# A change to a kernel

A Trainium2 kernel in raw Bass. Each change is traced through the code before it is run; then its result is given, and at the end why.

## The inputs

From the reference program:

~~~python
D_MODEL = 1024
BATCH = 1
SEQ = 256
DEPTH = 2
DEC_BATCH = 1
DEC_SEQ = 64
PAST_LEN = 512
CHUNK = 64
QBLOCK = 128
HEAD_DIM = 64
GROUP_WIDTH = D_MODEL // 4
N_GH = GROUP_WIDTH // HEAD_DIM
RMS_EPS = 1e-6
ROPE_THETA = 10000.0
LRU_WIDTH = GROUP_WIDTH
LRU_BLOCKS = N_GH
LRU_BLOCK = LRU_WIDTH // LRU_BLOCKS
CONV_W = 4
LRU_C = 8.0
MLA_HEADS = N_GH
MLA_Q_RANK = GROUP_WIDTH
MLA_KV_RANK = GROUP_WIDTH // 2
MLA_NOPE = HEAD_DIM
MLA_ROPE = HEAD_DIM // 2
MLA_V = HEAD_DIM
RET_HEADS = N_GH
RET_DK = HEAD_DIM
RET_DV = HEAD_DIM
MLSTM_HEADS = N_GH
MLSTM_DK = HEAD_DIM
MLSTM_DV = HEAD_DIM
FFN_HIDDEN = -(-8 * D_MODEL // (3 * 256)) * 256
IN_SIZES = (LRU_WIDTH, LRU_WIDTH,
            MLA_Q_RANK, MLA_KV_RANK, MLA_ROPE,
            RET_HEADS * RET_DK, RET_HEADS * RET_DK, RET_HEADS * RET_DV, RET_HEADS * RET_DV,
            MLSTM_HEADS * MLSTM_DK, MLSTM_HEADS * MLSTM_DK, MLSTM_HEADS * MLSTM_DV, MLSTM_HEADS * MLSTM_DV,
            2 * MLSTM_HEADS)
~~~

The reference program's inputs, by name, type and shape:

~~~text
x_prompt: float32 [1, 256, 1024]
x_sample: float32 [1, 64, 1024]
cache_mla_ckv: float32 [2, 1, 512, 128]
cache_mla_krope: float32 [2, 1, 512, 32]
state_lru_h: float32 [2, 1, 256]
state_lru_conv: float32 [2, 1, 3, 256]
state_ret: float32 [2, 1, 4, 64, 64]
state_mlstm_C: float32 [2, 1, 4, 64, 64]
state_mlstm_n: float32 [2, 1, 4, 64]
state_mlstm_m: float32 [2, 1, 4]
norm_mix: float32 [2, 1024]
w_in: float32 [2, 1024, 2984]
lru_conv_w: float32 [2, 4, 256]
lru_conv_b: float32 [2, 256]
lru_wa: float32 [2, 4, 64, 64]
lru_ba: float32 [2, 256]
lru_wx: float32 [2, 4, 64, 64]
lru_bx: float32 [2, 256]
lru_lambda: float32 [2, 256]
mla_q_norm: float32 [2, 256]
mla_wq_b: float32 [2, 256, 384]
mla_qn_norm: float32 [2, 64]
mla_qr_norm: float32 [2, 32]
mla_kv_norm: float32 [2, 128]
mla_kr_norm: float32 [2, 32]
mla_wkv_b: float32 [2, 128, 512]
mla_kn_norm: float32 [2, 64]
mlstm_b_if: float32 [2, 8]
out_norm: float32 [2, 1024]
w_out: float32 [2, 1024, 1024]
norm_ffn: float32 [2, 1024]
w_gu: float32 [2, 1024, 5632]
w_down: float32 [2, 2816, 1024]
~~~

## The kernel

This version passes the check below. Parts that the changes do not touch are left out, as marked.

~~~python
from contextlib import ExitStack
import numpy as np
import concourse.bass as bass
from concourse import mybir
ALU = mybir.AluOpType
ACT = mybir.ActivationFunctionType
AX = mybir.AxisListType
F32 = mybir.dt.float32
P = 128
D = 1024
KT = D // P
SEQ, DEC, PAST = 256, 64, 512
# ... lines 13 to 17 left out
H, HD = 4, 64
# ... lines 19 to 49 left out
def constants():
# ... lines 51 to 74 left out
    put("negmask", np.where(ok, 0.0, NEG))
# ... lines 76 to 159 left out
def build(nc, I, O):
    with ExitStack() as ctx:
# ... lines 162 to 164 left out
        def sem(name):
            if name not in sems:
                sems[name] = ctx.enter_context(nc.semaphore(name))
            return sems[name]
# ... lines 169 to 171 left out
        def C(name, rows=P):
            a, n = cat[name]
            return cst[0:rows, a:a + n]
        ident = C("ident")
# ... lines 176 to 232 left out
        r2b = [view(bstart + (1280 + h * T if h < 3 else 2560), T) for h in range(H)]
# ... lines 234 to 248 left out
        work = sb("work", [P, WORK])
# ... lines 250 to 264 left out
        dmx = part(512)
# ... lines 266 to 307 left out
        before = {}
# ... lines 309 to 336 left out
        def need(eng, name, l, n, k=None):
            assert per.setdefault(name, n) == n, name
            eng.wait_ge(sem(name), l * n + (n if k is None else k))
        def stepper(eng, chain):
            def step(ins, name=None, bank_read=None):
                if bank_read is not None:
                    use, l = bank_read
                    k = banks[use][0]
                    ins.then_inc(read[k], 1)
                    eng.wait_ge(read[k], l * nfill[k] + order[use])
                    return
                k = name or chain
                made[k] = made.get(k, 0) + 1
                ins.then_inc(sem(k), 1)
                eng.wait_ge(sem(k), made[k])
# ... lines 352 to 367 left out
        SMALL = []
# ... lines 369 to 386 left out
        GAINS, ROWLOADS, SMALL, CIN = SMALL[0], SMALL[1:], [], []
# ... lines 388 to 408 left out
        NTABLES = 16 * (len(SMALL[5::2]) + 1)
# ... lines 410 to 483 left out
        def _(pool):
# ... lines 485 to 489 left out
                if i < MSLOTS:
                    wait_filled(pool, "co3", l)
                else:
                    wait_used(pool, MIX_CHUNKS[i - MSLOTS], l)
                if i == 1:
                    need(pool, "h_sums", l, 4)
                wait_chunk(pool, name, l)
                a11, a12, a21, a22 = w[:, :, 0, 0, :], w[:, :, 1, 0, :], w[:, :, 0, 1, :], w[:, :, 1, 1, :]
                tt = nc.gpsimd.tensor_tensor
                step(tt(s3, a11, a21, ALU.subtract))
                step(tt(a21, a21, a22, ALU.add))
                step(tt(s2, a21, a11, ALU.subtract))
                step(tt(s4, a12, s2, ALU.subtract), "mixed")
            for n, t in enumerate((rows[:, :], cin[:, :, :, :, :], ct[:, :, :, :], wa[:, :, :, :], wx[:, :, :, :])):
                nc.gpsimd.memset(t, 0.0).then_inc(sem("cleared_small"), 1)
            nout = [0]
            def out(dst, src):
                nout[0] += 1
                pool.dma_start(dst, src, allow_slow_non_contiguous=True).then_inc(sem("out_done"), 16)
            def out_wait(mark):
                pool.wait_ge(sem("out_done"), 16 * mark)
            def load_latents(l):
                pool.dma_start(pckv[:, :, :], I["cache_mla_ckv"][l, 0].rearrange("(a p) c -> p a c", p=P)).then_inc(
                    sem("latents_loaded"), 16)
                pool.dma_start(wqb[:, :, :], I["mla_wq_b"][l].rearrange("(k p) n -> p k n", p=P)).then_inc(
                    sem("latents_loaded"), 16)
                pool.dma_start(wkvb[:, :], I["mla_wkv_b"][l]).then_inc(sem("latents_loaded"), 16)
            for l in range(DEPTH):
                if l == 0:
                    for n in range(2):
                        pool.wait_ge(sem("squared"), 2 * n + 2)
                        step(nc.gpsimd.tensor_tensor(hT[:, 2 * n, 0:T], hT[:, 2 * n, 0:T], hT[:, 2 * n + 1, 0:T], ALU.add),
                             "sq_pairs")
                    wait_chunk(pool, "ql", 0)
                    load_latents(0)
                    pool.wait_ge(sem("cleared_small"), 5)
                    for cdst, csrc in CIN:
                        pool.dma_start(cdst, csrc, allow_slow_non_contiguous=True).then_inc(sem("cin_loaded"), 16)
                    c1 = cat["negmask"][0]
                    pool.dma_start(cst[:, 2 * P:c1], I["consts"][:, 2 * P:c1]).then_inc(sem("consts_loaded"), 16)
                    for cdst, csrc in SMALL[0:4]:
                        pool.dma_start(cdst, csrc, allow_slow_non_contiguous=True).then_inc(sem("consts_loaded"), 16)
                    for cdst, csrc in SMALL[5::2]:
                        pool.dma_start(cdst, csrc, allow_slow_non_contiguous=True).then_inc(sem("tables_loaded"), 16)
                    pool.dma_start(cst[:, c1:], I["consts"][:, c1:]).then_inc(sem("tables_loaded"), 16)
                need(pool, "ckv_new", l, 1)
                out(O["p_ckv"][l, 0].rearrange("(t p) c -> p t c", p=P), ckvn[:, 0:2, :])
                out(O["s_ckv"][l, 0], ckvn[0:DEC, 2, :])
                need(pool, "krope_new", l, 1)
                out(O["p_krope"][l, 0].rearrange("(t p) c -> p t c", p=P), krr[:, 0:2, :])
                out(O["s_krope"][l, 0], krr[0:DEC, 2, :])
                need(pool, "m_rows", l, 1)
                pool.wait_ge(sem("tables_loaded"), NTABLES + 32 * l)
                for h in range(H):
                    arrived = sem("tables_loaded") if h < 2 else sem("latents_loaded")
                    pool.dma_start(r2b[h], r2[h:h + 1, :].unsqueeze(1).broadcast_to([1, P, T])).then_inc(arrived, 16)
                out(O["p_mm"][l].rearrange("b h -> h b"), mro[:, SEQ - 1:SEQ])
                out(O["s_mm"][l].rearrange("b h -> h b"), mro[:, T - 1:T])
                need(pool, "q_ready", l, 1)
                both, first = slice(QD, QD + 2), slice(QD, QD + 1)
                for x, n, masked, val in ((kT, KTILES * P, 64, NEG), (qT, TP, 0, 1.0)):
                    step(nc.gpsimd.memset(x[both, 0:n], 0.0))
                    step(nc.gpsimd.memset(x[both, P + masked:P + masked + 64], val))
                    step(nc.gpsimd.memset(x[first, P + masked:P + masked + 64], 0.0))
                    step(nc.gpsimd.memset(x[first, masked:masked + 64], val))
                pool.wait_ge(sem("out_done"), 16 * nout[0])
                now_made(pool, "b_out")
                def rotate(n):
                    p = n % 2
                    t2 = dmx[:, 0:T]
                    need(pool, "raw_c", l, 4, n + 1)
                    for q in range(4):
                        to, of = slice(32 * q, 32 * q + 32), slice(32 * (q ^ 1), 32 * (q ^ 1) + 32)
                        step(nc.gpsimd.tensor_copy(t2[to], raws[n][of]))
                    step(nc.gpsimd.tensor_tensor(t2, t2, C("sin_f"), ALU.mult))
                    step(nc.gpsimd.tensor_tensor(raws[n], raws[n], C("cos_f"), ALU.mult))
                    if n < 2:
                        for a in range(2):
                            rs = slice(a * HD, (a + 1) * HD)
                            step(nc.gpsimd.tensor_tensor(qh[rs, 2 * p + a, :], raws[n][rs], t2[rs], ALU.add),
# ... lines 570 to 575 stand in the diff
                            pool.wait_ge(sem("tables_loaded"), NTABLES)
                        need(pool, "decay_d", l, H)
                        wait_filled(pool, f"ds{H - 1}", l)
# ... lines 579 to 584 stand in the diff
                                out(O[pre + "_mC"][l, 0, h], sst[0:HD, h % 2, s, :])
                                out(O[pre + "_mn"][l, :, h, :], sst[HD:HD + 1, h % 2, s, :])
                            else:
                                out(O[pre + "_ret"][l, 0, h], sst[0:HD, h % 2, s, :])
                        pool.wait_ge(sem("out_done"), 16 * nout[0])
                        now_made(pool, "state_out")
                need(pool, "lru_x_in", l, 1)
                for s, (pre, e) in enumerate((("p", SEQ), ("s", 323))):
                    for k in range(2):
                        out(O[pre + "_lru_conv"][l, 0, :, k * P:(k + 1) * P].rearrange("j p -> p j"),
                            xpad[:, k, e:e + 3])
                need(pool, "lru_scanned", l, 1)
                for s, (pre, e) in enumerate((("p", SEQ - 1), ("s", AW - 1))):
                    for k in range(2):
                        out(O[pre + "_lru_h"][l, :, k * P:(k + 1) * P].rearrange("b p -> p b"),
                            ah[:, k, e:e + 1])
                pool.wait_ge(sem("out_done"), 16 * nout[0])
                now_made(pool, "a_out")
                if l + 1 < DEPTH:
                    wait_filled(pool, "kv2", l)
                    load_latents(l + 1)
                for i in range(MIXES):
                    mix_weights(l, i)
                if l + 1 < DEPTH:
                    wait_filled(pool, f"yc{NQ - 1}", l)
                    for t, val in ((qh[HD:P, 0::2, :], 0.0), (qh[0:HD, 1::2, :], 0.0), (kf[:, :, T:TP], 0.0),
                                   (wt[:, :, T:576], 0.0), (qg[:, :, DEC:P], 0.0), (vaug[:, :, :, HD:HD + 1], 1.0)):
                        step(nc.gpsimd.memset(t, val), "recleared")
            pool.wait_ge(sem("out_done"), 16 * nout[0])
        @block.tensor
        def _(pe):
            mm = nc.tensor.matmul
            def fill(ins, use):
                ins.then_inc(filled[banks[use][0]], 1)
            pe.wait_ge(sem("set_up"), 1)
            for _ in range(WARM):
                mm(ps[:, 7, 0:P], dmx[:, 0:P], dmx[:, 0:P], start=True, stop=True)
            pe.wait_ge(sem("x_cleared"), 1)
            def turn_x(ks):
                pe.wait_ge(sem(f"x_loaded{ks[0] // (KT // 2)}"), 64 if ks[0] == 0 else 48)
                for k in ks:
                    for t in range(NT):
                        ins = nc.tensor.transpose(ps[:, k, t * P:(t + 1) * P], xtm[:, t, k * P:(k + 1) * P], ident)
                    ins.then_inc(sem("pre_filled"), 1)
            turn_x(range(0, KT // 2))
            turn_x(range(KT // 2, KT))
            claim(pe, "ms1", 0)
            for n, k in enumerate((0, 2, 4, 5, 6, 7)):
                if n < 2:
                    pe.wait_ge(sem("sq_pairs"), n + 1)
                else:
                    need(pe, "squared", 0, 2 * KT, k + 1)
                ins = mm(bank("ms1", 0, T), C("ones"), hT[:, k, 0:T], start=(k == 0), stop=(k == KT - 1))
            fill(ins, "ms1")
            def norm_sum(use, l):
                claim(pe, use, l)
                for n, k in enumerate((0, KT - 2, KT - 1)):
                    if k >= KT - 2:
                        need(pe, "squared", l, 2 * KT, k + 1)
                    else:
                        pe.wait_ge(sem("sq_six"), l)
                    ins = mm(bank(use, 0, T), C("ones"), hT[:, k, 0:T], start=(n == 0), stop=(k == KT - 1))
                fill(ins, use)
            def feature(use, l, name, c, m, wait_h=False, ks=range(KT)):
                if ks[0] == 0:
                    claim(pe, use, l)
                    wait_chunk(pe, name, l)
                w = chunk(name, l, 256)
                for k in ks:
                    if wait_h:
                        need(pe, "normed", l, KT, k + 1)
                    ins = mm(bank(use, 0, T, m), w[:, k, c:c + m], hT[:, k, 0:T], start=(k == 0), stop=(k == KT - 1))
                if ks[-1] == KT - 1:
                    fill(ins, use)
            def value_tiles(which, l, p):
                u = f"{which}t{p}"
                claim(pe, u, l)
                need(pe, "v_raw", l, 4, (0 if which == "mv" else 2) + p + 1)
                if which == "rv":
                    need(pe, "wt_pad", l, 1)
# ... lines 665 to 706 left out
            def past_latents(l):
                claim(pe, "cpT", l)
                pe.wait_ge(sem("latents_loaded"), 48 + 80 * l)
# ... lines 710 to 712 left out
            for l in range(DEPTH):
# ... lines 714 to 776 left out
                for t in range(NT):
                    ins = mm(bank("qms", t, 1), qls[:, 0, t * P:(t + 1) * P], C("ones")[:, 0:1], start=True, stop=True)
# ... lines 779 to 787 left out
                if l == 0:
                    pe.wait_ge(sem("small_loaded"), 16 * len(SMALL[4::2]))
                    pe.wait_ge(sem("tables_loaded"), NTABLES)
# ... lines 791 to 807 left out
                mm(bank("gx", 0, H), C("ones", H), r3[:, DEC:DEC + H], start=True, stop=True)
                for p in range(2):
                    ins = mm(bank("gx", H + p * DEC, DEC), C("pairrow", H)[:, p * P:(p + 1) * P], r3[:, 0:DEC],
# ... lines 811 to 844 left out
                for h in range(H):
# ... lines 846 to 856 left out
                    head_out(f"do{h}", l, h, "w_d", HD + 1, ct[:, l, h, :], qg[:, h, :], True)
# ... lines 858 to 951 left out
                for t in range(2):
                    claim(pe, f"am{t}", l)
                    fill(mm(bank(f"am{t}", 0, AW), C("headmean"), an[:, t, :], start=True, stop=True), f"am{t}")
# ... lines 955 to 977 left out
                def first_units():
# ... lines 979 to 983 left out
                    def squares_sum(k, n):
                        need(pe, "squared", l, 2 * KT, KT + k + 1)
                        return mm(bank("ms2", 0, T), C("ones"), hT[:, k, 0:T], start=(n == 0), stop=(n == 1))
# ... lines 987 to 1105 left out
        def _(act):
# ... lines 1107 to 1143 left out
            for l in range(DEPTH):
# ... lines 1145 to 1153 left out
                        kv = bank(u, 0, 512).rearrange("p (h e) -> p h e", h=H)
                        step(A(vb[:, i, :, :], kv[:, :, HD:], ACT.Copy), "vb_ready")
                        if n0 + n > 0:
                            need(act, "k_ms", l, KTILES, n0 + n)
                        step(A(ksq[:, :, :], kv[:, :, 0:HD], ACT.Square), "k_squared")
                def latent_squares(p):
                    wait_filled(act, f"ql{p}", l)
                    step(A(qls[:, p, 0:T], bank(f"ql{p}", 0, T), ACT.Square), "qlat_sq")
                need(act, "arena_b", l, 1)
                if l > 0:
                    key_stats(PAST_TILES[0:2], 0)
                latent_squares(0)
                if l > 0:
                    key_stats(PAST_TILES[2:], 2)
                if l == 0:
                    past_copy(0)
                latent_squares(1)
                if l == 0:
                    key_stats(PAST_TILES, 0)
                need(act, "kvr_ms", l, 1)
                step(A(small[:, 0:NT], small[:, 8:8 + NT], ACT.Ln, scale=1.0 / KVR, bias=eps_c[:, :]))
                step(A(small[:, 3:3 + NT], small[:, 11:11 + NT], ACT.Ln, scale=1.0 / ROPE, bias=eps_c[:, :]))
                step(A(small[:, 0:6], small[:, 0:6], ACT.Exp, scale=-0.5), "kvr_rstd")
                if l == 0:
                    act.wait_ge(sem("cols_ready"), 2)
                need(act, "gif_abs", l, 1)
                step(A(lfr[:, :], lfr[:, :], ACT.Exp, scale=-1.0))
                step(A(lfr[:, :], lfr[:, :], ACT.Ln, bias=one_c[0:H, :]), "gif_ln")
                if l == 0:
                    act.wait_ge(sem("lam"), 1)
                    A(lamt[:, 1, :], lamt[:, 0, :], ACT.Exp, scale=-1.0).then_inc(sem("lam_exp"), 1)
                def value_raw(u, p):
                    wait_filled(act, u, l)
                    step(A(wt[:, p, 0:T], bank(u, 0, T), ACT.Copy), "v_raw")
                    now_read(act, u)
                def value_copy(which, grp, p):
                    u = f"{which}t{p}"
                    wait_filled(act, u, l)
                    step(A(vaug[:, :, 2 * p:2 * p + 2, 0:HD],
                           bank(u, 0, NT * P).rearrange("p (t h e) -> p t h e", t=NT, h=2), ACT.Copy), f"vaug_{grp}")
                    now_read(act, u)
                for p in range(2):
                    value_raw(f"mv{p}", p)
                wait_filled(act, "cnT", l)
                step(A(ckvT[:, 0:3 * P], bank("cnT", 0, 3 * P), ACT.Copy), "ckvT")
                now_read(act, "cnT")
                wait_filled(act, "qms", l)
                rsqrt_(l, small[:, 16:16 + NT], bank("qms", 0, NT), QR, name="qlat_rstd", use="qms")
                for p in range(2):
                    value_copy("mv", "d", p)
                need(act, "q_copied", l, 1)
                step(A(qsq[:, :, :, :].rearrange("p t h e -> p (t h e)"),
                       qtm[:, :, :, :].rearrange("p t h e -> p (t h e)"), ACT.Square), "q_squared")
                need(act, "q_ms", l, 1)
                step(A(small[:, 20:32], small[:, 44:56], ACT.Ln, scale=1.0 / HD, bias=eps_c[:, :]))
                step(A(small[:, 32:44], small[:, 56:68], ACT.Ln, scale=1.0 / ROPE, bias=eps_c[:, :]))
                step(A(small[:, 20:44], small[:, 20:44], ACT.Exp, scale=-0.5), "q_rstd")
                for p in range(2):
                    wait_filled(act, f"mk{p}", l)
                    step(A(kf[:, p, 0:T], bank(f"mk{p}", 0, T), ACT.Copy, scale=0.125), "mk_ready")
                    now_read(act, f"mk{p}")
                key_stats(range(3), KTILES - 3)
                need(act, "gate_arg", l, 2)
                sigmoid(gate[:, :, :].rearrange("p t n -> p (t n)"), one_c[:, :], "gate_d")
                need(act, "k_ms", l, KTILES)
                rsqrt_(l, small[:, 100:128], small[:, 72:100], HD, name="k_rstd")
                wait_filled(act, "rT", l)
                step(A(ctm[:, :, :].rearrange("p t h -> p (t h)"), bank("rT", 0, 12), ACT.Copy))
                step(A(em[:, :, :].rearrange("p t h -> p (t h)"), bank("rT", 12, 12), ACT.Exp), bank_read=("rT", l))
                wait_filled(act, "gx", l)
                step(A(glb[:, :], bank("gx", 0, H + 2 * DEC), ACT.Exp), "glb")
                now_read(act, "gx")
                wait_filled(act, "mkt", l)
                step(A(ktm[:, :, :].rearrange("p t n -> p (t n)"), bank("mkt", 0, NT * G), ACT.Copy), "ktm_d")
                now_read(act, "mkt")
                def raw_copy(n):
                    u = ("rq0", "rq1", "rk0", "rk1")[n]
                    wait_filled(act, u, l)
                    step(A(raws[n], bank(u, 0, T), ACT.Copy, scale=1.0 if n < 2 else 0.125), "raw_c")
                    now_read(act, u)
                raw_copy(0)
                for h in range(H):
                    need(act, "dmx", l, H, h + 1)
                    d = dh[:, h % 2, :]
                    step(A(d[:, 0:256], dmx[:, 0:256], ACT.Exp, bias=ctm[:, 0, h:h + 1]))
                    step(A(d[:, 256:384], dmx[:, 256:384], ACT.Exp, bias=ctm[:, 1, h:h + 1]))
                    step(A(d[:, 448:512], dmx[:, 448:512], ACT.Exp, bias=ctm[:, 2, h:h + 1]), "decay_d")
                    if h > 0:
                        raw_copy(h)
                def keys_copy(h):
                    wait_filled(act, f"bk{h}", l)
                    if h > 0:
                        wait_filled(act, f"bs{h - 1}", l)
                    step(A(kT[0:QD, :], bank(f"bk{h}", 0, KTILES * P, QD), ACT.Copy), "kT")
                    now_read(act, f"bk{h}")
                def exponentials(h):
                    need(act, "probs_max", l, H, h + 1)
                    if h > 0:
                        wait_filled(act, f"bp{h - 1}", l)
                    for n, (a, w_) in enumerate(((0, 128), (128, 256), (448, 576))):
                        ins = A(pr[:, a:a + w_], bank(f"bs{h}", a, w_), ACT.Exp,
                                bias=small[:, 128 + 3 * h + n:129 + 3 * h + n],
                                accum_out=small[:, 140 + 3 * h + n:141 + 3 * h + n])
                        step(ins, "probs" if n == 2 else None)
                    now_read(act, f"bs{h}")
                def probs_copy(h):
                    wait_filled(act, f"bp{h}", l)
                    if h > 0:
                        wait_filled(act, f"bo{h - 1}", l)
                    u = f"bp{h}"
                    step(A(pT[:, 0:384], bank(u, 0, 384), ACT.Copy))
                    step(A(pT[0:64, 384:512], bank(u, 384, 128, 64), ACT.Copy))
                    step(A(pT[:, 512:1024], bank(u, 512, 512), ACT.Copy), "pT")
                    now_read(act, u)
                def conv_input(k):
                    step(A(xpad[:, k, 259:262], cols[:, ROWS["conv0"] + l * 6 + k:ROWS["conv0"] + l * 6 + k + 5:2], ACT.Copy))
                    wait_filled(act, f"lx{k}", l)
                    step(A(xpad[:, k, 3:259], bank(f"lx{k}", 0, SEQ), ACT.Copy))
                    step(A(xpad[:, k, 262:326], bank(f"lx{k}", SEQ, DEC), ACT.Copy), "xpad")
                    now_read(act, f"lx{k}")
                def gelu_input(k):
                    wait_filled(act, f"lg{k}", l)
                    step(A(lg[:, k, 0:SEQ], bank(f"lg{k}", 0, SEQ), ACT.Copy))
                    step(A(lg[:, k, AS:AW], bank(f"lg{k}", SEQ, DEC), ACT.Copy), "lg")
                    now_read(act, f"lg{k}")
                keys_copy(0)
                wait_filled(act, f"do{H - 1}", l)
                value_raw("rv0", 0)
                keys_copy(1)
                exponentials(0)
                need(act, "yms_d", l, 1)
                rsqrt_(l, yst[:, 1, :], yst[:, 0, :], HD, name="yrstd_d")
                value_raw("rv1", 1)
                probs_copy(0)
                exponentials(1)
                keys_copy(2)
                value_copy("rv", "c", 0)
                conv_input(0)
                probs_copy(1)
                value_copy("rv", "c", 1)
                exponentials(2)
                keys_copy(3)
                conv_input(1)
                probs_copy(2)
                exponentials(3)
                probs_copy(3)
                need(act, "ri_arg", l, 4)
                sigmoid(ri[:, :, :, :].rearrange("p g k n -> p (g k n)"), one_c[:, :], "ri")
                wait_filled(act, "rkt", l)
                step(A(ktm[:, :, :].rearrange("p t n -> p (t n)"), bank("rkt", 0, NT * G), ACT.Copy), "ktm_c")
                now_read(act, "rkt")
                need(act, "yms_b", l, 1)
                rsqrt_(l, yst[:, 4, :], yst[:, 3, :], HD, name="yrstd_b")
                fl = lambda x: x[:, :, :].rearrange("p k n -> p (k n)")
                need(act, "ay", l, 1)
                step(A(fl(aw), fl(ay), ACT.Exp), "aw")
                step(A(fl(an), fl(aw), ACT.Ln), "an")
                need(act, "rg_arg", l, 2)
                sigmoid(raw[:, 0:2, :].rearrange("p k n -> p (k n)"), one_c[:, :], "rg_sig")
                gelu_input(0)
                if l == 0:
                    act.wait_ge(sem("lam"), 2)
                for t in range(2):
                    step(A(aa[:, t, :], ri[:, 0, t, :], ACT.Exp, scale=c8[:, 2 * l + t:2 * l + t + 1]))
                need(act, "ln_args", l, 1)
                step(A(fl(ln3), fl(ln3), ACT.Ln), "ln_done")
# ... lines 1320 to 1369 left out
        def _(dve):
            step = stepper(dve, "dve_chain")
            v = nc.vector
            step(v.memset(dmx[:, 0:P], 0.0), "set_up")
# ... lines 1374 to 1390 left out
            def rope_t(x, out, heads):
                c2 = C("cos_t").rearrange("p (t n) -> p t n", t=NT)
                sn = C("sin_t").rearrange("p (t n) -> p t n", t=NT)
# ... lines 1394 to 1400 left out
            def group_tail(l, grp, y, stat):
# ... lines 1402 to 1404 left out
                step(v.tensor_reduce(yst[:, stat, :], ysq[:, :, :, :].rearrange("p t h e -> p (t h) e"), AX.X, ALU.add),
                     f"yms_{grp}")
            def group_tail2(l, grp, y, stat):
                need(dve, f"yrstd_{grp}", l, 1)
                yv = y[:, :, :, :].rearrange("p t h e -> p (t h) e")
                step(v.tensor_tensor(yv, yv, yst[:, stat + 1, :].unsqueeze(2).broadcast_to([P, NT * H, HD]), ALU.mult),
                     f"y_{grp}")
# ... lines 1412 to 1449 left out
            for l in range(DEPTH):
# ... lines 1451 to 1499 left out
                                     bcn[:, l, 0:KVR].unsqueeze(1).broadcast_to([P, NT, KVR]), ALU.mult), "ckv_new")
                for p in range(2):
                    wait_filled(dve, f"mo{p}", l)
                    step(v.tensor_scalar(gate[:, p, :], bank(f"mo{p}", 0, T), SIG_MIN, None, ALU.max), "gate_arg")
                    now_read(dve, f"mo{p}")
                wait_filled(dve, "mig", l)
                step(v.tensor_scalar(gif[:, :], bank("mig", 0, T, H), col("b_i", l, H), None, ALU.add), bank_read=("mig", l))
                wait_filled(dve, "mfg", l)
                step(v.tensor_scalar(gff[:, :], bank("mfg", 0, T, H), col("b_f", l, H), None, ALU.add), bank_read=("mfg", l))
                step(v.scalar_tensor_tensor(out=lfr[:, :], in0=gff[:, :], scalar=-1.0, in1=gff[:, :],
                                            op0=ALU.mult, op1=ALU.max), "gif_abs")
                step(v.tensor_tensor(krn[:, :, :], krn[:, :, :],
                                     small[:, 3:6].unsqueeze(2).broadcast_to([P, NT, ROPE]), ALU.mult))
                step(v.tensor_tensor(krn[:, :, :], krn[:, :, :],
                                     bcn[:, l, KVR:KVR + ROPE].unsqueeze(1).broadcast_to([P, NT, ROPE]), ALU.mult))
                c2, sn, lo, hi = rope_t(None, None, False)
                rt = sc[:, :, 0:32]
                step(v.tensor_tensor(lo(rt), hi(krn[:, :, :]), sn, ALU.mult))
                step(v.tensor_tensor(hi(rt), lo(krn[:, :, :]), sn, ALU.mult))
                step(v.tensor_tensor(krr[:, :, :], krn[:, :, :], c2, ALU.mult))
                step(v.tensor_tensor(lo(krr[:, :, :]), lo(krr[:, :, :]), lo(rt), ALU.subtract))
                step(v.tensor_tensor(hi(krr[:, :, :]), hi(krr[:, :, :]), hi(rt), ALU.add), "krope_new")
                if l == 0:
                    state_tables()
                    lam_tables()
                need(dve, "gif_ln", l, 1)
                step(v.scalar_tensor_tensor(out=lfr[:, :], in0=gff[:, :], scalar=0.0, in1=lfr[:, :],
                                            op0=ALU.min, op1=ALU.subtract))
                need(dve, "qlat_rstd", l, 1)
                for t in range(NT):
                    wait_filled(dve, f"qt{t}", l)
                    step(v.tensor_scalar(qtm[:, t, :, :].rearrange("p h e -> p (h e)"), bank(f"qt{t}", 0, H * QD),
                                         small[:, 16 + t:17 + t], None, ALU.mult), bank_read=(f"qt{t}", l))
                now_made(dve, "q_copied")
                one = C("ones", H)[:, 0:1]
                for a, e, init in ((0, SEQ, 0.0), (SEQ, T, m0[:, l:l + 1])):
                    step(v.tensor_tensor_scan(bro[:, a:e], C("ones", H)[:, 0:1].broadcast_to([H, e - a]), lfr[:, a:e],
                                              0.0, ALU.mult, ALU.add))
                    step(v.tensor_tensor_scan(mro[:, a:e], lfr[:, a:e], gif[:, a:e], init, ALU.add, ALU.max))
                step(v.tensor_tensor(r1[:, 0:T], gif[:, :], bro[:, :], ALU.subtract))
                step(v.tensor_tensor(r2[:, :], bro[:, :], mro[:, :], ALU.subtract))
                step(v.tensor_scalar(r3[:, 0:DEC], r2[:, SEQ:T], m0[:, l:l + 1], None, ALU.add))
                step(v.tensor_scalar(r3[:, DEC:DEC + H], ident[0:H, 0:H], r3[:, DEC - 1:DEC], None, ALU.mult))
                step(v.tensor_scalar(nm[:, 0:T], mro[:, :], -1.0, None, ALU.mult), "m_rows")
                need(dve, "q_squared", l, 1)
                q12 = qtm[:, :, :, :].rearrange("p t h e -> p (t h) e")
                s12 = qsq[:, :, :, :].rearrange("p t h e -> p (t h) e")
                step(v.tensor_reduce(small[:, 44:56], s12[:, :, 0:HD], AX.X, ALU.add))
                step(v.tensor_reduce(small[:, 56:68], s12[:, :, HD:], AX.X, ALU.add), "q_ms")
                for p in range(2):
                    wait_filled(dve, f"mq{p}", l)
                    for a in range(2):
                        rs = slice(a * HD, (a + 1) * HD)
                        ins = v.tensor_copy(qh[rs, 2 * p + a, :], ps[rs, banks[f"mq{p}"][0], 0:T])
                        step(ins, "mq_ready" if a else None)
                    now_read(dve, f"mq{p}")
                need(dve, "q_rstd", l, 1)
                step(v.tensor_tensor(q12[:, :, 0:HD], q12[:, :, 0:HD],
                                     small[:, 20:32].unsqueeze(2).broadcast_to([P, 12, HD]), ALU.mult))
                step(v.tensor_tensor(q12[:, :, HD:], q12[:, :, HD:],
                                     small[:, 32:44].unsqueeze(2).broadcast_to([P, 12, ROPE]), ALU.mult))
                step(v.tensor_tensor(q12[:, :, HD:], q12[:, :, HD:],
                                     bcn[:, l, KVR + ROPE:].unsqueeze(1).broadcast_to([P, 12, ROPE]), ALU.mult))
                c2, sn, lo, hi = rope_t(None, None, True)
                x, tmp = qtm[:, :, :, HD:], qsq[:, :, :, 0:32]
                step(v.tensor_tensor(lo(tmp), hi(x), sn, ALU.mult))
                step(v.tensor_tensor(hi(tmp), lo(x), sn, ALU.mult))
                step(v.tensor_tensor(x, x, c2, ALU.mult))
                step(v.tensor_tensor(lo(x), lo(x), lo(tmp), ALU.subtract))
                step(v.tensor_tensor(hi(x), hi(x), hi(tmp), ALU.add), "q_ready")
                key_copies(range(3), KTILES - 3)
                if l == 0:
                    dve.wait_ge(sem("small_loaded"), 16 * len(SMALL[4::2]))
                    dve.wait_ge(sem("tables_loaded"), NTABLES)
                need(dve, "glb", l, 1)
                for p in range(2):
                    step(v.tensor_tensor(qg[:, 2 * p:2 * p + 2, 0:DEC], qh[:, 2 * p:2 * p + 2, SEQ:T],
                                         glb[:, H + p * DEC:H + (p + 1) * DEC].unsqueeze(1).broadcast_to([P, 2, DEC]),
                                         ALU.mult), "qg_d" if p else None)
                wait_bank_read(dve, "rT", l)
# ... lines 1580 to 1593 stand in the diff
                def d_values(h):
                    u = f"do{h}"
                    wait_filled(dve, u, l)
                    o = bank(u, 0, 195).rearrange("p (t e) -> p t e", t=NT)
                    rr = yst[:, 2, 0:3]
                    step(v.scalar_tensor_tensor(out=rr, in0=o[:, :, HD], scalar=-1.0, in1=em[:, :, h],
                                                op0=ALU.mult, op1=ALU.max))
                    step(v.tensor_tensor(rr, rr, o[:, :, HD], ALU.max))
                    step(v.reciprocal(rr, rr))
                    step(v.tensor_tensor(ytm[:, :, h, :], o[:, :, 0:HD], rr.unsqueeze(2).broadcast_to([P, NT, HD]), ALU.mult))
                def d_state(h):
                    u = f"do{h}"
                    gstate = l * 2 * H + h
                    if gstate >= 2:
                        dve.wait_ge(sem("state_out"), gstate - 1)
                    step(v.tensor_copy(sst[:, h % 2, 0, :], bank(u, 200, 64, HD + 1)))
                    step(v.scalar_tensor_tensor(out=sst[:, h % 2, 1, :], in0=csn[:, l, h, :], scalar=glb[0:HD + 1, h:h + 1],
# ... lines 1611 to 1617 stand in the diff
                        step(v.tensor_copy(kb[:, i, :, HD:], src.unsqueeze(1).broadcast_to([P, H, ROPE])))
                    need(dve, "k_rstd", l, 1)
                    k28 = kb[:, :, :, :].rearrange("p k h e -> p (k h) e")
                    step(v.tensor_tensor(k28[:, :, 0:HD], k28[:, :, 0:HD],
                                         small[:, 100:128].unsqueeze(2).broadcast_to([P, 28, HD]), ALU.mult), "kb_ready")
                for h in range(H):
                    need(dve, "decay_d", l, H, h + 1)
                    wait_filled(dve, f"ds{h}", l)
                    for a, n in SCORE_PARTS:
# ... lines 1627 to 1634 stand in the diff
                        d_out(h - 1)
                d_values(H - 1)
                step(v.memset(wt[:, :, T:TP], 0.0), "wt_pad")
                def carry_c():
                    need(dve, "rq_ready", l, 2)
                    cr = C("cross").rearrange("p (k n) -> p k n", k=2)
                    for p in range(2):
                        step(v.tensor_tensor(qg[:, 2 * p:2 * p + 2, 0:DEC], qh[:, 2 * p:2 * p + 2, SEQ:T],
                                             cr[:, p, :].unsqueeze(1).broadcast_to([P, 2, DEC]), ALU.mult),
                             "qg_c" if p else None)
                def queries(h):
                    wait_filled(dve, f"bq{h}", l)
                    if h > 0:
                        wait_filled(dve, f"bs{h - 1}", l)
                    step(v.tensor_scalar(qT[0:QD, :], bank(f"bq{h}", 0, TP, QD), gq[0:QD, l:l + 1], None, ALU.mult), "qT")
                    now_read(dve, f"bq{h}")
                def maxima(h):
                    wait_filled(dve, f"bs{h}", l)
                    for n, (a, w_) in enumerate(((0, 128), (128, 256), (448, 576))):
                        step(v.tensor_reduce(small[:, 128 + 3 * h + n:129 + 3 * h + n], bank(f"bs{h}", a, w_), AX.X, ALU.max,
                                             negate=True), "probs_max" if n == 2 else None)
                def b_out(h):
                    need(dve, "probs", l, H, h + 1)
                    rs3 = small[:, 152 + 3 * h:155 + 3 * h]
                    step(v.reciprocal(rs3, small[:, 140 + 3 * h:143 + 3 * h]))
                    wait_filled(dve, f"bo{h}", l)
                    step(v.tensor_tensor(ybm[:, 0:2, h, :], bank(f"bo{h}", 0, 128).rearrange("p (t e) -> p t e", t=2),
                                         rs3[:, 0:2].unsqueeze(2).broadcast_to([P, 2, HD]), ALU.mult))
                    step(v.tensor_scalar(ybm[0:DEC, 2, h, :], bank(f"bo{h}", 128, 64, DEC), rs3[0:DEC, 2:3], None, ALU.mult),
                         bank_read=(f"bo{h}", l))
                def gate_arg(p):
                    wait_filled(dve, f"rg{p}", l)
                    step(v.tensor_scalar(raw[:, p, :], bank(f"rg{p}", 0, T), SIG_MIN, None, ALU.max), "rg_arg")
                    step(v.tensor_copy(gate[:, p, :], bank(f"rg{p}", 0, T)))
                    now_read(dve, f"rg{p}")
                def convolve(k):
                    step(v.memset(xpad[:, k, 0:3], 0.0))
                    need(dve, "xpad", l, 2, k + 1)
                    wj = lambda j: col("conv_w", l * 8 + j * 2 + k)
                    step(v.tensor_scalar(xc[:, k, :], xpad[:, k, 0:AW], wj(0), col("conv_b", 2 * l + k), ALU.mult, ALU.add))
                    for j in range(1, CONV):
                        step(v.scalar_tensor_tensor(out=xc[:, k, :], in0=xpad[:, k, j:j + AW], scalar=wj(j), in1=xc[:, k, :],
                                                    op0=ALU.mult, op1=ALU.add), "conv_done" if (k == 1 and j == 3) else None)
                def gates_in(t):
                    for g_, u in enumerate((f"ga{t}", f"gx{t}_")):
                        wait_filled(dve, u, l)
                        step(v.tensor_scalar(ri[:, g_, t, :], bank(u, 0, AW), col(("ba", "bx")[g_], 2 * l + t), SIG_MIN,
                                             ALU.add, ALU.max), "ri_arg")
                        now_read(dve, u)
                queries(0)
                d_state(H - 1)
                maxima(0)
                queries(1)
                group_tail(l, "d", ytm, 0)
                group_tail2(l, "d", ytm, 0)
                maxima(1)
                need(dve, "gate_d", l, 1)
                group_out(l, "dT", 6, True)
                b_out(0)
                queries(2)
                maxima(2)
                b_out(1)
                queries(3)
                convolve(0)
                maxima(3)
                b_out(2)
                convolve(1)
                now_made(dve, "lru_x_in")
                carry_c()
                gate_arg(0)
                gates_in(0)
                gates_in(1)
                gate_arg(1)
                need(dve, "ri", l, 1)
                for t in range(2):
                    step(v.tensor_scalar(ay[:, t, :], ri[:, 0, t, :], c16[:, 2 * l + t:2 * l + t + 1], -41.5, ALU.mult, ALU.max),
                         "ay" if t else None)
                b_out(3)
                group_tail(l, "b", ybm, 3)
                dec = C("decay").rearrange("p (h n) -> p h n", h=H)
# ... lines 1715 to 1911 left out
~~~

## The check

Each version is built for the chip and then run in the instruction-level simulator with its race detector on. The run must end, and the outputs must be finite and agree with the reference within bounds. A version can fail by a data race, a semaphore race, a deadlock, NaN or inf, wrong values, a read of memory that it has not written, or a refusal by the build. The simulator fills memory that was never written with NaN and refuses most reads of bytes that still belong to an earlier tile.

## Change 1, to the kernel above

~~~diff
--- before.py
+++ after.py
@@ -570,6 +570,18 @@
                                  "rq_ready" if a else None)
                     else:
                         step(nc.gpsimd.tensor_tensor(kf[:, p, 0:T], raws[n], t2, ALU.add), "rk_ready")
+                def decay_arg(h):
+                    if h < 2:
+                        pool.wait_ge(sem("tables_loaded"), NTABLES + 32 * (l + 1))
+                    else:
+                        pool.wait_ge(sem("latents_loaded"), 80 * (l + 1))
+                    if h > 0:
+                        need(pool, "decay_d", l, H, h)
+                    for a, q0, n in ((0, 0, 256), (256, 128, 128), (448, 256, 64)):
+                        step(nc.gpsimd.tensor_tensor(dmx[:, a:a + n], r2b[h][:, q0:q0 + n], C("negmask")[:, a:a + n],
+                                                     ALU.add), "dmx" if a == 448 else None)
+                decay_arg(0)
+                decay_arg(1)
                 for grp in "dc":
                     if grp == "c":
                         if l == 0:
@@ -579,6 +591,8 @@
                         for n in range(4):
                             rotate(n)
                     for h in range(H):
+                        if grp == "d" and h + 2 < H:
+                            decay_arg(h + 2)
                         need(pool, f"state_{grp}", l, H, h + 1)
                         for s, pre in ((0, "p"), (1, "s")):
                             if grp == "d":
@@ -1580,14 +1594,6 @@
                 def tails(h, src, e):
                     end = src[:, 255::128].unsqueeze(2).broadcast_to([P, NT, e])
                     return v.tensor_tensor(vw[:, h % 2, :, 0:e], vaug[:, :, h, 0:e], end, ALU.mult)
-                def decay_arg(h):
-                    if h < 2:
-                        dve.wait_ge(sem("tables_loaded"), NTABLES + 32 * (l + 1))
-                    else:
-                        dve.wait_ge(sem("latents_loaded"), 80 * (l + 1))
-                    for a, q0, n in ((0, 0, 256), (256, 128, 128), (448, 256, 64)):
-                        step(v.tensor_tensor(dmx[:, a:a + n], r2b[h][:, q0:q0 + n], C("negmask")[:, a:a + n], ALU.add),
-                             "dmx" if a == 448 else None)
                 def d_out(h):
                     d_values(h)
                     d_state(h)
@@ -1611,7 +1617,6 @@
                                                 in1=bank(u, 264, 64, HD + 1), op0=ALU.mult, op1=ALU.add), "state_d")
                     now_read(dve, u)
                 need(dve, "vaug_d", l, 2)
-                decay_arg(0)
                 def key_rows():
                     for i in range(KTILES):
                         src = krr[:, i, :] if i < 3 else pkr[:, l, i - 3, :]
@@ -1627,8 +1632,6 @@
                         step(v.tensor_tensor(wt[:, h % 2, a:a + n], bank(f"ds{h}", a, n), dh[:, h % 2, a:a + n], ALU.mult))
                     now_read(dve, f"ds{h}")
                     step(tails(h, dh[:, h % 2, :], HD + 1), "w_d")
-                    if h + 1 < H:
-                        decay_arg(h + 1)
                     if h == 0:
                         key_rows()
                     if h > 0:
~~~

### Trace

1. The hunks, in the diff's order.
 - Hunk 1 adds `decay_arg` on the Pool queue. It touches `dmx` columns 0:256, 256:384 and 448:512, `r2b[h]`, `negmask`, and the semaphores `tables_loaded`, `latents_loaded`, `decay_d` and `dmx`. Calls for h = 0 and 1 precede the state loop.
 - Hunk 2 calls `decay_arg(h + 2)` in the "d" state loop, ahead of the `state_d` wait.
 - Hunk 3 deletes the DVE definition and its two kinds of wait.
 - Hunk 4 deletes the DVE call for h = 0.
 - Hunk 5 deletes the DVE calls for h = 1 to 3, which stood after `tails`.

2. Are the operands legal on Pool? `dmx`, `r2b[h]` and `C("negmask")` are all SBUF. The Trainium skill's GPSIMD page bars PSUM and allows an elementwise `tensor_tensor`. Each piece has matching widths: 256, 128 and 64. T is 320, so `r2b[h][:, 256:320]` is in range. This is legal.

3. Are the inputs present? The Pool queue issues the `negmask` load on `tables_loaded`, and the broadcasts of rows 0 and 1 also increment it by 32 per layer. The waits are NTABLES+32 at l=0 and NTABLES+64 at l=1. Rows 2 and 3 arrive with 48+32 = 80 per layer on `latents_loaded`, and the waits are 80 and 160. `load_latents(l + 1)` is issued only after the whole state loop, so it cannot fill the l=0 count early. Each wait demands the total of everything issued so far, which closes the question.

4. Is `dmx` protected between heads? Head 1 waits `need(pool, "decay_d", l, H, h)` for count 1, head 2 for 2, head 3 for 3 (plus 4 per layer). ACT's last Exp on `dmx` for the preceding head carries that increment, and `step` waits on each earlier Exp of ACT. `rotate` then writes `dmx` after `need(pool, "decay_d", l, H)`. The next layer's `decay_arg(0)` is on the same queue, and each `step` waits for completion. At l=0 the PE warm-up reads of `dmx` precede the transposes and the query matmuls, and `q_ready` follows from those. The Trainium skill's TensorE page says matmuls complete in order. The semaphore `dmx` has one incrementing engine in the printed lines, and ACT's `need(act, "dmx", l, H, h + 1)` still counts four per layer. No fault here.

5. Could Pool's later reads of `r2b` meet a DVE write that formerly followed them in DVE order? `key_rows` at h=0 writes `kb` while Pool may read `r2b[1]`. The final multiply scales `kb[..., 0:HD]` in place, so those columns were filled before it, while `r2b` was in use or close to it. An overlap is implausible, though the `kb` layout is left out. The Pool memsets into `kT` and `qT` follow the `r2b` loads in the passing code. ACT's `kT`, `pr` and `pT` writes come after the four decay heads. DVE's `queries` and `b_out` come after it has seen `decay_d` 4, which implies all `dmx` reads. Nothing printed fails.

6. Is there a cycle? Pool runs args 0, 1 and 2, then waits `state_d` 1. DVE emits `state_d` 1 in its h=1 trip, which needs `decay_d` 2, and that needs args 0 and 1. Pool then stores, increments `state_out`, and runs arg 3, which needs `decay_d` 3 from arg 2. `state_d` 2 comes in the h=2 trip and needs `decay_d` 3. `state_d` 3 comes in the h=3 trip, after `decay_d` 4, and needs `state_out` 1, already reached at l=0. At l=1, `gstate` 4 waits for 3 and 5 waits for 4, within layer 0's eight increments. The printed lines hold no cycle.

7. What else did the removed position order? ACT writes `d = dh[:, h % 2, :]`, a buffer of two slots. DVE reads it in trip h: the multiplies `bank(f"ds{h}", a, n), dh[:, h % 2, a:a + n]` and `step(tails(h, dh[:, h % 2, :], HD + 1), "w_d")`.
 Before the change, the `dmx` increment for head 2 came from DVE after `tails(1, ...)`, hence after `tails(0, ...)`. ACT's wait for `dmx` 3 therefore also released slot 0.
 After the change that increment comes from Pool.

8. Heads traced by slot.
 - Head 0 uses slot 0 and head 1 slot 1. ACT can write both without waiting for DVE's reads in this layer.
 - Head 2 uses slot 0 again. Pool's `decay_arg(2)` is called in the trip h=0 before `need(pool, f"state_{grp}", l, H, h + 1)`. Its waits are `latents_loaded` 80 and `decay_d` 2. Both `decay_d` increments come from ACT and say nothing of DVE having read slot 0. DVE could still be waiting for `ds0` or be in the multiply of trip 0.
 - Head 3 uses slot 1. `decay_arg(3)` is called after `need(pool, "state_d", l, H, 1)`. DVE raises that in `d_out(0)` of trip 1, after `tails(1, ...)`. Slot 1 is safe.
 So head 2 alone lost its edge.

9. Does another ACT wait restore it? Between `decay_d` 2 and the head 2 Exps, ACT runs `raw_copy(1)`, which waits for `rq1` to be filled. If PE issues `rq1` only after `head_out("do0", ...)`, which consumes `w_d` 1, then that fill proves `tails(0, ...)` done. If PE issues `rq1` beside the scores of head 1, before `do0`, the fill proves nothing. The PE loop body between `for h in range(H):` and `head_out` is left out, so this edge cannot be settled. `now_read` in `raw_copy` only announces a read. No printed ACT wait names `w_d`, `state_d` or `ds0`.

10. Effect if the edge is missing: the first Exp of head 2 writes `dh[:, 0, 0:256]` while DVE reads the same bytes for head 0. ACT and DVE are independent queues, so the detector would report SBUF accesses with no order between them. Values might also be wrong, but the race is met first. Layer 1 has the same shape.

11. `wt` and `vw` are written by DVE itself, and their guards are outside the diff. DVE's view of the `r2b` loads survives through Pool's waits, `dmx` and `decay_d`. These places add no fault.

12. Weighing: counts, legality, `dmx` and progress all hold. The one ordering that printed lines no longer supply is DVE's read of `dh` slot 0 for head 0 against ACT's write for head 2. Only an unprinted placement of `rq1` behind `do0` on PE could supply it, and prefetching it ahead of `do0` is equally natural. The forecast is a data race on `dh`, with real uncertainty from that hidden placement.

Verdict before the run: it fails with a data race (chance of passing: 39 in 100).

### Result

The version failed with a data race.

~~~text
RaceCondition: Single-core race (core 0)
WRITE(work) without proper synchronization with prior op READ(work) which is DVE instruction #129, but this WRITE is only synchronized with DVE instructions through #126.
Prior Instruction I-7343 : DVE TensorTensor wait:S[filled2]>=4 out=[dt.float32@work_set+7052:[[10770, 128], [1, 384]]] in=[dt.float32@ps_set+1024:[[4096, 128], [1, 384]], dt.float32@work_set+6028:[[10770, 128], [1, 384]]] op=AluOpType.mult  update:S[dve_chain]++1
Current Instruction I-5960 : ACT Activation wait:S[dmx]>=3 out=[dt.float32@work_set+6028:[[10770, 128], [1, 256]]] in=[dt.float32@work_set+5516:[[10770, 128], [1, 256]], dt.float32@ctm_set+2:[[12, 128], [1, 1]], 1, 0] func=ActivationFunctionType.Exp  update:S[act_chain]++1
~~~

## Trying a fix

Step 8 found this: ACT's 256-wide Exp at `work_set+6028`, after `dmx` 3, is head 2; DVE I-7343, #129, is head 0's 384-wide read of that slot, ordered only through #126. ACT must see `w_d` h-1 before reuse; this covers head 3 too.

~~~diff
--- before.py
+++ after.py
@@ -1249,4 +1249,6 @@
                 for h in range(H):
                     need(act, "dmx", l, H, h + 1)
+                    if h > 1:
+                        need(act, "w_d", l, H, h - 1)
                     d = dh[:, h % 2, :]
                     step(A(d[:, 0:256], dmx[:, 0:256], ACT.Exp, bias=ctm[:, 0, h:h + 1]))
~~~

`w_d` h-1 follows all DVE reads of the slot that head h reuses, including the `tails` read. DVE reaches counts 1 and 2 with `decay_d` 1 and 2, so no cycle appears in the printed lines. The count H matches one `w_d` per head, and `head_out` likely waits with it. The main risk is another buffer, such as a `raws` area, that relied on the removed DVE order and that the first race hid. Chance of passing: 82 in 100.

The patched version passed the check.

The pass confirms that a `w_d` wait closes the race and deadlocks nothing in the simulator; the patched version was not run on a chip. It cures the fault, and all additions stay on Pool. "this covers head 3 too" names an edge that `state_d` 1 already supplied. By the printed lines, Pool's `decay_arg(2)` could take the wait for the first `w_d` of the layer instead; that version was not run.

## Why change 1 failed

Engines are ordered only by semaphores, as the Trainium skill's overview states, so a slot that one engine rewrites after another has read it needs a wait, direct or through other engines, that follows the last read. Before the change, DVE's program order put `decay_arg(2)` behind `tails(0, ...)`, so ACT's wait for the `dmx` increment carried that proof as well. On a chip the same edge is missing, and head 0's weights could be overwritten before they are read (not run).

The trace in hindsight. The forecast was right. Steps 7 and 8 decided it: the lost DVE edge, head 2, slot 0, with head 3 still covered by `state_d` 1.

Step 6 is false in "At l=1, `gstate` 4 waits for 3 and 5 waits for 4, within layer 0's eight increments". `gstate = l * 2 * H + h` gives 8 to 11, waiting for 7, 8, 9 and 10; the last two need layer 1's own increments. Pool makes those after `state_d` 5 and 6, so the printed lines still show no cycle.

Step 9 rested on left-out PE lines, whether filling `rq1` proves `do0`. The message settles it: no edge reached ACT beyond DVE #126. Step 5's `kb` layout was left out too; the patched version keeps those accesses and passed the race detector.

To carry over. When the producer of a semaphore moves to another engine, list every buffer whose reuse the old producer's program order also released, here a two-slot buffer read by that engine, and find another wait that covers each slot's last reader.
